# A change to a kernel

A Trainium2 kernel in Tile for eight cores. Each change is traced through the code before it is run; then its result is given, and at the end why.

## The inputs

From the reference program:

~~~python
D_MODEL = 1024
BATCH = 1
SEQ = 256
DEPTH = 2
CHUNK = 64
Q_BLOCK = 128
ATTN_HEADS = 4
ATTN_WIDTH = D_MODEL // 2
ATTN_HEAD_DIM = ATTN_WIDTH // (2 * ATTN_HEADS)
POOL_WINDOWS = (2, 4, 8, 16)
POOL_GROUPS = len(POOL_WINDOWS)
POOL_WIDTH = D_MODEL // 4
POOL_GROUP_DIM = POOL_WIDTH // POOL_GROUPS
LRU_WIDTH = D_MODEL // 4
LRU_BLOCKS = 4
LRU_BLOCK_DIM = LRU_WIDTH // LRU_BLOCKS
LRU_C = 8.0
CONV_WIDTH = 4
MIX_WIDTH = ATTN_WIDTH + POOL_WIDTH + LRU_WIDTH
IN_WIDTH = 3 * ATTN_WIDTH + POOL_WIDTH + 2 * LRU_WIDTH
IN_SPLITS = (ATTN_WIDTH, 2 * ATTN_WIDTH, 3 * ATTN_WIDTH,
             3 * ATTN_WIDTH + POOL_WIDTH, 3 * ATTN_WIDTH + POOL_WIDTH + LRU_WIDTH)
D_FF = ((8 * D_MODEL // 3 + 127) // 128) * 128
N_EXPERTS = 8
TOP_K = 2
MOE_BLOCK = 256
LN_EPS = 1e-5
HEAD_NORM_EPS = 1e-5
kernel_name = 'hybrid_diffattn_pool_rglru_moe_deepnorm'
~~~

The reference program's inputs, by name, type and shape, before any split over the cores:

~~~text
x: bfloat16 [1, 256, 1024]
w_in: bfloat16 [2, 1024, 2304]
w_out: bfloat16 [2, 1024, 1024]
attn_lambda: bfloat16 [2, 4, 64]
attn_subln_g: bfloat16 [2, 128]
pool_w: bfloat16 [2, 4, 64, 64]
pool_scale: bfloat16 [2, 256]
conv_w: bfloat16 [2, 4, 256]
conv_b: bfloat16 [2, 256]
lru_wa: bfloat16 [2, 4, 64, 64]
lru_ba: bfloat16 [2, 256]
lru_wi: bfloat16 [2, 4, 64, 64]
lru_bi: bfloat16 [2, 256]
lru_lambda: bfloat16 [2, 256]
ln1_g: bfloat16 [2, 1024]
ln1_b: bfloat16 [2, 1024]
ln2_g: bfloat16 [2, 1024]
ln2_b: bfloat16 [2, 1024]
ffn_w_gate: bfloat16 [1, 1024, 2816]
ffn_w_up: bfloat16 [1, 1024, 2816]
ffn_w_down: bfloat16 [1, 2816, 1024]
router_w: bfloat16 [1, 1024, 8]
moe_w_gate: bfloat16 [1, 8, 1024, 2816]
moe_w_up: bfloat16 [1, 8, 1024, 2816]
moe_w_down: bfloat16 [1, 8, 2816, 1024]
~~~

## The kernel

This version passes the check below. Parts that the changes do not touch are left out, as marked.

~~~python
import math
import concourse.tile as tile
import concourse.bass as bass
from concourse import mybir
A8 = ("core_a", "core_b", "hbm")
BF = mybir.dt.bfloat16
F32 = mybir.dt.float32
I32 = mybir.dt.int32
ACT = mybir.ActivationFunctionType
ALU = mybir.AluOpType
AX = mybir.AxisListType
GROUPS = [list(range(8))]
ALPHA = 4.0 ** 0.25
CAP = 128
LN_EPS = 1e-5
NEG = -1.0e30
def input_shard_spec():
    return {
        "w_out": (None, None, A8),
        "ffn_w_gate": (None, None, A8),
        "ffn_w_up": (None, None, A8),
        "ffn_w_down": (None, A8, None),
        "moe_w_gate": (None, A8, None, None),
        "moe_w_up": (None, A8, None, None),
        "moe_w_down": (None, A8, None, None),
    }
def kernel(tc, ins, outs):
# ... lines 28 to 32 left out
    grp = pid % 4
    def bcast(ap, n, axis=1):
        return ap
    import contextlib
    es = contextlib.ExitStack()
    with es:
        cst = es.enter_context(tc.sbuf_pool(name="cst", bufs=1))
        wp = es.enter_context(tc.sbuf_pool(name="wts", bufs=1))
        act = es.enter_context(tc.sbuf_pool(name="act", bufs=1))
        tmp = es.enter_context(tc.sbuf_pool(name="tmp", bufs=3))
        ps = es.enter_context(tc.psum_pool(name="ps", bufs=7))
        pw = es.enter_context(tc.psum_pool(name="pw", bufs=1))
        wbank = pw.tile([128, 512], F32, name="wbank")
        def bank(dt=F32, shape=None):
            t = ps.tile([128, 512] if dt == F32 else [128, 1024], dt, name="bank", tag="bank")
            return t
        s.preload_act_table_set("natural_log_exp_and_others")
        x_tok = act.tile([128, 2, 1024], BF, name="x_tok", tag="tok")
# ... lines 51 to 58 left out
        def after(d, *insts):
            for i_ in insts:
                tc.add_manual_dep(d.ins, i_.ins.name, mybir.DependencyInfo(mybir.DependencyClass.Sync, mybir.DependencyReason.DATA), reason="order of the loads")
            return d
        def load_w_in(l, *first):
            w_in_t.append(wp.tile([128, 8, 3, 128], BF, name=f"w_in{l}", tag="w_in", bufs=1))
            src = ins["w_in"][l].rearrange("(k p) c -> p k c", p=128)
            for j in range(3):
                off = c_s + a_s * (bases[j] - heads[j] - 256) + heads[j]
                off = nc.snap(off, engines=[mybir.EngineType.SP], min_val=0, max_val=2304 - 128)
                d = after(nc.sync.dma_start(out=w_in_t[l][:, :, j, :], in_=src[:, :, bass.ds(off, 128)]), *first)
            return d
        w_first = load_w_in(0)
        w_out_t = []
        def load_w_out(l, *first):
            w = wp.tile([128, 8, 128], BF, name=f"w_out{l}", tag=f"w_out{l}", bufs=1)
            src = ins["w_out"][l]
            after(nc.sync.dma_start(out=w[:, 0:4, :], in_=src[0:512, :].rearrange("(r p) d -> p r d", p=128)), *first)
            after(nc.sync.dma_start(out=w[0:64, 4:8, :], in_=src[768:1024, :].rearrange("(r p) d -> p r d", p=64)), *first)
            after(nc.sync.dma_start(out=w[64:128, 4:8, :], in_=src[512:768, :].rearrange("(r p) d -> p r d", p=64)), *first)
            w_out_t.append(w)
        prow = cst.tile([128, 128], BF, name="prow")
        v.memset(prow[:], 0.0)
        prow2 = cst.tile([64, 128], BF, name="prow2")
        goff = grp * 64
        lruw = cst.tile([64, 2, 3, 64], BF, name="lruw")
# ... lines 85 to 92 left out
        lam_in = cst.tile([128, 2, 4, 64], BF, name="lam_in")
# ... lines 94 to 97 left out
        fg = wp.tile([128, 8, 352], BF, name="fg", tag="fg")
        fu = wp.tile([128, 8, 352], BF, name="fu", tag="fu")
        fd = wp.tile([128, 3, 1024], BF, name="fd", tag="fd")
        after(nc.sync.dma_start(out=fg[:], in_=ins["ffn_w_gate"][0].rearrange("(k p) f -> p k f", p=128)), w_first)
        after(nc.sync.dma_start(out=fu[:], in_=ins["ffn_w_up"][0].rearrange("(k p) f -> p k f", p=128)), w_first)
        after(nc.sync.dma_start(out=fd[:, 0:2, :], in_=ins["ffn_w_down"][0][0:256].rearrange("(k p) f -> p k f", p=128)), w_first)
        fd_ld = after(nc.sync.dma_start(out=fd[0:96, 2, :], in_=ins["ffn_w_down"][0][256:352]), w_first)
        gb = cst.tile([128, 4, 128], BF, name="gb")
        wr_t = cst.tile([128, 8, 8], BF, name="wr_t")
        def load_late(first):
            for j, n in enumerate(("ln1_g", "ln1_b", "ln2_g", "ln2_b")):
                after(nc.sync.dma_start(out=gb[:, j, :], in_=ins[n][1, bass.ds(pid * 128, 128)].partition_broadcast(128)), first)
            after(nc.sync.dma_start(out=wr_t[:], in_=ins["router_w"][0].rearrange("(k p) e -> p k e", p=128)), first)
        mg = wp.tile([128, 8, 2816], BF, name="mg")
        mu = wp.tile([128, 8, 2816], BF, name="mu")
        md = wp.tile([128, 9, 1024], BF, name="md")
# ... lines 114 to 123 left out
        def stream(n, first):
            for _ in range(n):
                if bulk_i[0] >= len(bulk):
                    return
                o, i_ = bulk[bulk_i[0]]
                bulk_i[0] += 1
                after(nc.sync.dma_start(out=o, in_=i_), first)
        dmat = tmp.tile([128, 2, 256], F32, name="dmat", tag="ex", bufs=2)
        g.iota(dmat[:], pattern=[[-128, 2], [1, 256]], base=0, channel_multiplier=-1, allow_small_or_imprecise_dtypes=True)
        tcnt = tmp.tile([128, 256], F32, name="tcnt", tag="f256", bufs=7)
        g.iota(tcnt[:], pattern=[[1, 256]], base=1, channel_multiplier=0, allow_small_or_imprecise_dtypes=True)
        identf = cst.tile([128, 128], F32, name="identf")
        v.memset(identf[:], 1.0)
        g.affine_select(out=identf[:], in_=identf[:], pattern=[[-1, 128]], base=0, channel_multiplier=1, compare_op=ALU.is_equal, fill=0.0)
        ident = cst.tile([128, 128], BF, name="ident")
        v.tensor_copy(out=ident[:], in_=identf[:])
        onesm = cst.tile([128, 1], BF, name="onesm")
        v.memset(onesm[:], 1.0 / 1024)
        onesf = cst.tile([128, 128], F32, name="onesf")
        v.memset(onesf[:], 1.0)
        ones = cst.tile([128, 128], BF, name="ones")
        v.memset(ones[:], 1.0)
        triu = cst.tile([128, 128], BF, name="triu")
        v.memset(triu[:], 1.0)
        g.affine_select(out=triu[:], in_=triu[:], pattern=[[1, 128]], base=0, channel_multiplier=-1, compare_op=ALU.is_gt, fill=0.0)
        iota_c = cst.tile([128, 128], F32, name="iota_c")
        g.iota(iota_c[:], pattern=[[1, 128]], base=0, channel_multiplier=0, allow_small_or_imprecise_dtypes=True)
        qz = cst.tile([128, 2, 256], BF, name="qz")
        v.memset(qz[:], 0.0)
        mrow = cst.tile([128, 128], BF, name="mrow")
        v.memset(mrow[:], 0.0)
        v.memset(mrow[0:1, 0:64], 1.0)
        nrow = cst.tile([128, 128], BF, name="nrow")
        v.memset(nrow[:], 0.0)
        v.memset(nrow[0:1, 64:128], NEG)
        epsc = cst.tile([128, 1], F32, name="epsc")
        v.memset(epsc[:], 1e-5)
        onec = cst.tile([128, 1], F32, name="onec")
        v.memset(onec[:], 1.0)
        tinyc = cst.tile([128, 1], F32, name="tinyc")
        v.memset(tinyc[:], 1.0e-36)
        zpad = cst.tile([64, 260], BF, name="zpad")
        v.memset(zpad[:, 0:3], 0.0)
        def warm(n, rhs):
            for _ in range(n):
                pe.matmul(wbank[:, 0:256], ones[:], rhs, start=True, stop=True)
        hT = act.tile([128, 8, 256], BF, name="xT", tag="hT", bufs=1)
# ... lines 171 to 187 left out
        wtab = cst.tile([128, 4], F32, name="wtab")
        for i in range(4):
            v.memset(wtab[:, i:i + 1], float(2 << i))
        win = cst.tile([128, 1], F32, name="win")
        v.tensor_copy(out=win[:], in_=wtab[:, bass.ds(grp, 1)])
        g.tensor_scalar(out=tcnt[:], in0=tcnt[:], scalar1=win[:], scalar2=None, op0=ALU.min)
        after(s.activation(out=tcnt[:], in_=tcnt[:], func=ACT.Ln), xt_s)
        s.activation(out=tcnt[:], in_=tcnt[:], func=ACT.Exp, scale=-1.0)
        qmat = cst.tile([128, 2, 256], BF, name="qmat")
        for i in range(2):
            b1 = tmp.tile([128, 256], F32, name="b1", tag="f256", bufs=7)
# ... lines 199 to 205 left out
        par = cst.tile([128, 96], F32, name="par")
        s.copy(out=par[:, 64:84], in_=pps[:, 0:20])
        def P(i, p0=0, p1=128):
            return par[p0:p1, i:i + 1]
        L1G, L1B, L2G, L2B, CW, CB, BA, BI, LAM, PSC, SUB = 0, 16, 32, 48, 64, 72, 74, 76, 78, 80, 82
        lrug = cst.tile([64, 2, 4, 192], BF, name="lrug", tag="lrug", bufs=1)
        cbb = cst.tile([64, 2], BF, name="cbb")
        gbias = cst.tile([128, 2], F32, name="gbias")
        e_ = cst.tile([64, 8], F32, name="e_")
        u_ = cst.tile([64, 8], F32, name="u_")
        lsum = cst.tile([128, 2, 2], F32, name="lsum")
        drv = cst.tile([128, 16], F32, name="drv")
        def lru_params():
# ... lines 219 to 237 left out
            v.tensor_tensor(out=u_[:, 6:8], in0=u_[:, 6:8], in1=u_[:, 4:6], op=ALU.add)
            v.tensor_tensor(out=u_[:, 2:4], in0=u_[:, 2:4], in1=u_[:, 4:6], op=ALU.add)
            v.reciprocal(out=u_[:, 2:4], in_=u_[:, 2:4])
            v.tensor_tensor(out=u_[:, 6:8], in0=u_[:, 6:8], in1=u_[:, 2:4], op=ALU.mult)
            v.tensor_tensor(out=u_[:, 6:8], in0=u_[:, 6:8], in1=e_[:, 2:4], op=ALU.mult)
            v.tensor_scalar(out=e_[:, 0:2], in0=e_[:, 0:2], scalar1=0.0, scalar2=None, op0=ALU.max)
            e_done = v.tensor_tensor(out=e_[:, 0:2], in0=e_[:, 0:2], in1=u_[:, 6:8], op=ALU.add)
            v.tensor_scalar(out=drv[0:64, 0:2], in0=e_[:, 0:2], scalar1=-16.0, scalar2=None, op0=ALU.mult)
            v.tensor_scalar(out=drv[0:64, 2:4], in0=e_[:, 0:2], scalar1=-8.0, scalar2=None, op0=ALU.mult)
            v.tensor_scalar(out=drv[0:64, 4:6], in0=e_[:, 0:2], scalar1=16.0 * math.sqrt(0.5), scalar2=None, op0=ALU.mult)
            v.tensor_scalar(out=drv[64:128, 8:10], in0=par[64:128, PSC:PSC + 2], scalar1=-1.0, scalar2=None, op0=ALU.mult)
        def attn_params(first):
            linit = [0.8 - 0.6 * math.exp(-0.3 * l) for l in range(2)]
            for l in range(2):
                v.tensor_scalar(out=drv[:, 10 + l:11 + l], in0=P(SUB + l), scalar1=1.0 - linit[l], scalar2=None, op0=ALU.mult)
            lpr = tmp.tile([128, 2, 2, 64], F32, name="lpr", tag="f256", bufs=7)
            lv = lam_in[:].rearrange("p l (a b) d -> p l a b d", b=2)
            for l in range(2):
                after(v.tensor_tensor(out=lpr[:, l], in0=lv[:, l, :, 0, :], in1=lv[:, l, :, 1, :], op=ALU.mult), first)
            v.tensor_reduce(out=lsum[:], in_=lpr[:], axis=AX.X, op=ALU.add)
            s.activation(out=lsum[:], in_=lsum[:], func=ACT.Exp)
            for l in range(2):
                v.scalar_tensor_tensor(out=drv[:, 12 + l:13 + l], in0=lsum[:, l, 1:2], scalar=linit[l], in1=lsum[:, l, 0:1], op0=ALU.subtract, op1=ALU.subtract)
        gcol = cst.tile([128, 3, 8, 2], BF, name="gcol")
        aown = cst.tile([128, 8], F32, name="aown")
        def ln_params():
            pps2 = bank(BF)
            pe.transpose(pps2[:, 0:64], prow2[:], ident[0:64, 0:64])
            v.tensor_copy(out=par[:, 0:64], in_=pps2[:, 0:64])
            for n, (gi, bi) in enumerate(((L1G, L1B), (L2G, L2B), (L1G + 8, L1B + 8))):
                v.tensor_scalar(out=gcol[:, n, :, 0], in0=par[:, gi:gi + 8], scalar1=-1.0, scalar2=None, op0=ALU.mult)
                v.tensor_copy(out=gcol[:, n, :, 1], in_=par[:, bi:bi + 8])
            for n, c in enumerate((L1G, L1B, L2G, L2B)):
                v.tensor_scalar(out=aown[:, n:n + 1], in0=par[:, bass.ds(pid + c, 1)], scalar1=ALPHA, scalar2=None, op0=ALU.mult)
            for n, c in enumerate((L1G, L2G)):
                v.tensor_copy(out=aown[:, 4 + n:5 + n], in_=par[:, bass.ds(pid + c, 1)])
        csr = cst.tile([128, 1096], BF, name="csr")
        v.memset(csr[:], 0.0)
        srow = cst.tile([128, 256], BF, name="srow")
        v.memset(srow[:], 0.0)
        def fold(n, w, c0):
            M = w.shape[2]
            p = bank()
            for k in range(8):
                pe.matmul(p[0:2, 0:M], gcol[:, n, k, :], w[:, k, :], start=(k == 0), stop=(k == 7))
            s.copy(out=csr[0:2, c0:c0 + M], in_=p[0:2, 0:M])
        def allgather(out, in_, name):
            with tc.collective(replica_groups=GROUPS, shared_outs=[out], sems=1, stream=name) as cc:
                (r,) = cc.sems
                inc = cc.remote_dma_broadcast_einops(out, in_, remote_sem=r, repeat="R p f -> S p R f")
                cc.wait_inc(r, inc, acquire=[out])
        def alltoall(out, in_, name):
            with tc.collective(replica_groups=GROUPS, shared_outs=[out], sems=1, stream=name) as cc:
                (r,) = cc.sems
                inc = cc.remote_dma_broadcast_einops(out, in_, remote_sem=r, rearrange="R P S F -> S P R F")
                cc.wait_inc(r, inc, acquire=[out])
        def norm_stats(z, name, between):
            sp = bank()
            zsq = tmp.tile([128, 256], BF, name="zsq", tag="sq", bufs=2)
            s.activation(out=zsq[:], in_=z, func=ACT.Square)
            for i in range(2):
                pe.matmul(sp[:, i:i + 1], z[:, 128 * i:128 * i + 128], onesm[:], start=True, stop=True)
                pe.matmul(sp[:, 2 + i:3 + i], zsq[:, 128 * i:128 * i + 128], onesm[:], start=True, stop=True)
            s4 = tmp.tile([128, 4], F32, name="s4l")
            v.tensor_copy(out=s4[:, 0:2], in_=sp[:, 0:2])
            v.tensor_scalar(out=s4[:, 2:4], in0=sp[:, 2:4], scalar1=LN_EPS / 8, scalar2=None, op0=ALU.add)
            sall = act.tile([128, 8, 4], F32, name=f"sall_{name}")
            allgather(sall[:], s4[:], f"s{name}")
            between()
            return sall
        def stat_cols(sall, name):
            st = act.tile([128, 16], F32, name=f"st_{name}")
            v.tensor_reduce(out=st[:, 4:8], in_=sall[:].rearrange("p r c -> p c r"), axis=AX.X, op=ALU.add)
            v.scalar_tensor_tensor(out=st[:, 8:10], in0=st[:, 4:6], scalar=-1.0, in1=st[:, 4:6], op0=ALU.mult, op1=ALU.mult)
            v.tensor_tensor(out=st[:, 10:12], in0=st[:, 6:8], in1=st[:, 8:10], op=ALU.add)
            s.activation(out=st[:, 12:14], in_=st[:, 10:12], func=ACT.Ln)
            s.activation(out=st[:, 6:8], in_=st[:, 12:14], func=ACT.Exp, scale=-0.5)
            return st
        last_exp = [None]
        def table(name, first):
            return after(s.preload_act_table_set(name), first)
        def stat_rows(st, name, mean_too=True):
            cb = tmp.tile([128, 2, 2], BF, name="cb")
# ... lines 321 to 324 left out
            for i in range(2):
                pe.transpose(rp[0:2, 128 * i:128 * i + 128], cb[:, i, :], ident[:])
            v.tensor_copy(out=srow[0:2, :], in_=rp[0:2, 0:256])
            if not mean_too:
                return None
            bp = bank()
            mb = act.tile([128, 512], F32, name=f"mb_{name}", tag="mb", bufs=1)
            for j in (2, 3, 0, 1):
                dg = tmp.tile([128, 128], F32, name="dg", bufs=2)
                v.tensor_scalar(out=dg[:], in0=identf[:], scalar1=st[:, 4 + j:5 + j], scalar2=None, op0=ALU.mult)
                pe.matmul(bp[:, 128 * j:128 * j + 128], onesf[:], dg[:], start=True, stop=True)
                if j == 3:
                    s.copy(out=mb[:, 256:512], in_=bp[:, 256:512])
            s.copy(out=mb[:, 0:256], in_=bp[:, 0:256])
            return mb
        def residual(z, mb, n, name, first=None):
            r = act.tile([128, 256], F32, name=f"res_{name}", tag="res", bufs=1)
            r0 = g.tensor_tensor(out=r[:], in0=z[:], in1=mb[:, 0:256], op=ALU.subtract)
            if first is not None:
                after(r0, first)
            g.tensor_tensor(out=r[:], in0=r[:], in1=mb[:, 256:512], op=ALU.mult)
            g.tensor_scalar(out=r[:], in0=r[:], scalar1=aown[:, 2 * n:2 * n + 1], scalar2=aown[:, 2 * n + 1:2 * n + 2], op0=ALU.mult, op1=ALU.add)
            return r
        def scaled(res, n, name):
            rg = act.tile([128, 256], F32, name=f"rg_{name}", tag="resg", bufs=1)
            g.tensor_scalar(out=rg[:], in0=res, scalar1=aown[:, 4 + n:5 + n], scalar2=None, op0=ALU.mult)
            return rg
        def finish_z(zp, res, rg, n, name):
            z = act.tile([128, 256], BF, name=f"z_{name}", tag="z", bufs=2)
            zx = z
            if n is not None:
                zx = act.tile([128, 256], BF, name=f"zg_{name}", tag="zg", bufs=1)
                v.scalar_tensor_tensor(out=zx[:], in0=zp[:, 0:256], scalar=aown[:, 4 + n:5 + n], in1=rg[:], op0=ALU.mult, op1=ALU.add)
            else:
                v.tensor_tensor(out=z[:], in0=res, in1=zp[:, 0:256], op=ALU.add)
            zall = exchange_z(zx, name)
            if n is not None:
                v.tensor_tensor(out=z[:], in0=res, in1=zp[:, 0:256], op=ALU.add)
            return z, zall
        def exchange_z(z, name):
            zall = act.tile([128, 8, 256], BF, name=f"zall_{name}", tag="zall", bufs=2)
            allgather(zall[:], z[:], name)
            return zall
        def mixing(l, hT, kp, qp, stats=None):
            w = w_in_t[l]
            yT = act.tile([128, 256], BF, name="mix_yT")
            C0 = 704
            if stats is not None:
                st, mb = stats
                rb = mb[:, 256:512]
            def proj_T(dst, j, c0, c1):
                for k in range(8):
                    m = pe.matmul(dst[0:c1 - c0, 0:256], w[:, k, j, c0:c1], hT[:, k, :], start=(k == 0), stop=(k == 7 and stats is None))
                if stats is not None:
                    pe.matmul(dst[0:c1 - c0, 0:256], csr[:, C0 + 128 * j + c0:C0 + 128 * j + c1], srow[:], start=False, stop=True)
            def proj_tok(dst, j, c0, c1):
                n = c1 - c0
                for i in range(2):
                    for k in range(8):
                        pe.matmul(dst[:, n * i:n * i + n], hT[:, k, 128 * i:128 * i + 128], w[:, k, j, c0:c1], start=(k == 0), stop=(k == 7 and stats is None))
                    if stats is not None:
                        pe.matmul(dst[:, n * i:n * i + n], srow[:, 128 * i:128 * i + 128], csr[:, C0 + 128 * j + c0:C0 + 128 * j + c1], start=False, stop=True)
            if stats is not None:
                pe.matmul(kp[:, 0:256], csr[:, C0:C0 + 128], srow[:], start=False, stop=True)
                pe.matmul(qp[:, 0:256], csr[:, C0 + 128:C0 + 256], srow[:], start=False, stop=True)
            with tc.If(pid < 4) as cmp:
                vp = bank()
                kT = act.tile([128, 256], BF, name="mix_kT", tag="mix_kT", bufs=1)
                if stats is None:
                    v.tensor_copy(out=kT[:], in_=kp[:, 0:256])
                else:
                    v.tensor_tensor(out=kT[:], in0=kp[:, 0:256], in1=rb, op=ALU.mult)
                    rq = tmp.tile([128, 4], F32, name="rq")
                    v.tensor_scalar(out=rq[:, 0:2], in0=st[:, 6:8], scalar1=0.125, scalar2=None, op0=ALU.mult)
                    v.tensor_scalar(out=rq[:, 2:4], in0=st[:, 6:8], scalar1=-0.125, scalar2=None, op0=ALU.mult)
                s.copy(out=qz[0:64, 0, :], in_=qp[0:64, 0:256])
                v.tensor_copy(out=qz[64:128, 1, :], in_=qp[64:128, 0:256])
                order = (1, 0)
                sps, mxs, exs, pTs = {}, {}, {}, {}
                for b in order:
# ... lines 405 to 407 left out
                    for m in range(2):
                        pe.matmul(sps[b][:, m, :], qz[:, m, 128 * b:128 * b + 128], kT[:, 0:ke], start=True, stop=False)
                        pe.matmul(sps[b][:, m, ke - 128:ke], mrow[:], nrow[:], start=False, stop=True)
                proj_tok(vp, 2, 0, 128)
                warm(7, kT[:])
                vt = act.tile([128, 2, 128], BF, name="mix_vt", tag="mix_vt", bufs=1)
                for b in order:
                    mx = tmp.tile([128, 8], F32, name="mx")
                    mxs[b] = mx
                    v.tensor_reduce(out=mx[:, 0:2], in_=sps[b], axis=AX.X, op=ALU.max)
                    mxd = v.tensor_scalar(out=mx[:, 2:4], in0=mx[:, 0:2], scalar1=(-0.125 if stats is None else rq[:, 2 + b:3 + b]), scalar2=None, op0=ALU.mult)
                if l == 0:
                    attn_params(mxd)
                for b in order:
                    ke = 128 * (b + 1)
                    mx = mxs[b]
                    ex = tmp.tile([128, 2, 256], BF, name="ex", tag="exb", bufs=2)
# ... lines 425 to 427 left out
                for i in range(2):
                    if stats is None:
                        after(s.copy(out=vt[:, i, :], in_=vp[:, 128 * i:128 * i + 128]), exd)
                    else:
                        after(s.activation(out=vt[:, i, :], in_=vp[:, 128 * i:128 * i + 128], func=ACT.Copy, scale=st[:, 6 + i:7 + i]), exd)
                for b in order:
                    mx = mxs[b]
                    v.reciprocal(out=mx[:, 6:8], in_=mx[:, 4:6])
                    dgs = tmp.tile([128, 2, 128], BF, name="dgs", tag="dgs", bufs=4)
                    v.tensor_scalar(out=dgs[:, 0, :], in0=ident[:], scalar1=mx[:, 6:7], scalar2=None, op0=ALU.mult)
                    v.tensor_scalar(out=dgs[:, 1, :], in0=ident[:], scalar1=mx[:, 7:8], scalar2=drv[:, 12 + l:13 + l], op0=ALU.mult, op1=ALU.mult)
                    tp = bank()
                    for i in range(b + 1):
                        for m in range(2):
                            pe.matmul(tp[:, 128 * i:128 * i + 128], exs[b][:, m, 128 * i:128 * i + 128], dgs[:, m, :], start=(m == 0), stop=(m == 1))
                    pT = tmp.tile([128, 256], BF, name="pT", tag="pT", bufs=2)
                    pTs[b] = pT
                    if b == 1:
                        v.tensor_copy(out=pT[:, 0:256], in_=tp[:, 0:256])
                    else:
                        s.copy(out=pT[:, 0:128], in_=tp[:, 0:128])
                op_ = bank()
                rm = tmp.tile([128, 8], F32, name="rm", tag="mx")
                on = tmp.tile([128, 256], BF, name="on", tag="pd", bufs=2)
                sq = tmp.tile([128, 256], BF, name="sq", tag="sq", bufs=2)
# ... lines 453 to 462 left out
                s.activation(out=rm[:, 4:6], in_=rm[:, 2:4], func=ACT.Exp, scale=-0.5)
                tp = bank()
                for b in range(2):
                    dg2 = tmp.tile([128, 128], BF, name="dg2", bufs=2)
                    v.tensor_scalar(out=dg2[:], in0=ident[:], scalar1=rm[:, 4 + b:5 + b], scalar2=None, op0=ALU.mult)
                    pe.matmul(tp[:, 128 * b:128 * b + 128], on[:, 128 * b:128 * b + 128], dg2[:], start=True, stop=True)
                v.tensor_scalar(out=yT[:], in0=tp[:, 0:256], scalar1=drv[:, 10 + l:11 + l], scalar2=None, op0=ALU.mult)
            with cmp.Else():
                gp = bank()
                f64 = lambda nm: tmp.tile([64, 260], F32, name=nm, tag="f256", bufs=7)
                xpb = zpad
# ... lines 474 to 479 left out
                uT = act.tile([64, 256], BF, name="mix_uT", tag="mix_kT", bufs=1)
                s.copy(out=uT[:], in_=qp[0:64, 0:256])
                rp = bank()
                for j in range(4):
                    pe.matmul(rp[:, 0:256], lrug[:, l, j, 0:128], xpb[:, j:j + 256], start=(j == 0), stop=(j == 3))
                proj_T(gp, 2, 64, 128)
                xcp = bank()
                for j in range(4):
                    pe.matmul(xcp[0:64, 0:256], lrug[:, l, j, 128:192], xpb[:, j:j + 256], start=(j == 0), stop=(j == 3))
                th = act.tile([128, 256], F32, name="mix_th", tag="th")
                v.tensor_scalar(out=th[:], in0=rp[:, 0:256], scalar1=gbias[:, l:l + 1], scalar2=-44.0, op0=ALU.add, op1=ALU.max)
                xg = f64("mix_xg")[:, 0:256]
                if stats is None:
                    s.copy(out=xg[:], in_=gp[0:64, 0:256])
                else:
                    v.tensor_tensor(out=xg[:], in0=gp[0:64, 0:256], in1=rb[0:64, :], op=ALU.mult)
                s.activation(out=th[:], in_=th[:], func=ACT.Exp, scale=-1.0)
                s.activation(out=th[:], in_=th[:], func=ACT.Ln, scale=1.0, bias=onec[:])
                rv = f64("mix_rv")[:, 0:256]
                s.activation(out=rv[:], in_=th[0:64, :], func=ACT.Exp, scale=-1.0)
                a2 = f64("mix_a2")[:, 0:256]
                s.activation(out=a2[:], in_=rv[:], func=ACT.Exp, scale=drv[0:64, l:l + 1])
                hy = f64("mix_hy")[:, 0:256]
                s.activation(out=hy[:], in_=rv[:], func=ACT.Square, scale=drv[0:64, 4 + l:5 + l])
                iv = f64("mix_iv")[:, 0:256]
                s.activation(out=iv[:], in_=th[64:128, :], func=ACT.Exp, scale=-1.0)
                x2 = act.tile([64, 256], F32, name="mix_x2", tag="zg", bufs=1)
                s.activation(out=x2[:], in_=xg[:], func=ACT.Square, scale=math.sqrt(0.044715))
                av = f64("mix_av")[:, 0:256]
                yv = f64("mix_yv")[:, 0:256]
                v.tensor_scalar(out=yv[:], in0=rv[:], scalar1=drv[0:64, l:l + 1], scalar2=None, op0=ALU.mult)
                v.tensor_tensor(out=hy[:], in0=hy[:], in1=yv[:], op=ALU.add)
                v.scalar_tensor_tensor(out=a2[:], in0=a2[:], scalar=-1.0, in1=hy[:], op0=ALU.add, op1=ALU.min)
                v.tensor_tensor(out=a2[:], in0=a2[:], in1=yv[:], op=ALU.max)
                s.activation(out=a2[:], in_=a2[:], func=ACT.Ln, scale=-1.0, bias=tinyc[0:64, :])
                s.activation(out=a2[:], in_=a2[:], func=ACT.Exp, scale=0.5)
                s.activation(out=av[:], in_=rv[:], func=ACT.Exp, scale=drv[0:64, 2 + l:3 + l])
                v.scalar_tensor_tensor(out=x2[:], in0=x2[:], scalar=1.0, in1=xg[:], op0=ALU.add, op1=ALU.mult)
                v.tensor_scalar(out=x2[:], in0=x2[:], scalar1=-27.0, scalar2=None, op0=ALU.max)
                v.scalar_tensor_tensor(out=iv[:], in0=xcp[0:64, 0:256], scalar=P(CB + l, 0, 64), in1=iv[:], op0=ALU.add, op1=ALU.mult)
                v.tensor_tensor(out=a2[:], in0=a2[:], in1=iv[:], op=ALU.mult)
                hh = yv
                v.tensor_tensor_scan(out=hh[:], data0=av[:], data1=a2[:], initial=0.0, op0=ALU.mult, op1=ALU.add)
                s.activation(out=x2[:], in_=x2[:], func=ACT.Exp, scale=-2.0 * math.sqrt(2.0 / math.pi))
                s.activation(out=x2[:], in_=x2[:], func=ACT.Ln, scale=1.0, bias=onec[0:64, :])
# ... lines 525 to 528 left out
                for i in range(2):
                    pe.matmul(up[:, 64 * i:64 * i + 64], uT[:, 128 * i:128 * i + 128], lruw[:, l, 2, :], start=True, stop=True)
                ut = act.tile([128, 2, 64], BF, name="mix_ut", tag="mix_vt", bufs=1)
                for i in range(2):
                    if stats is None:
                        s.copy(out=ut[:, i, :], in_=up[:, 64 * i:64 * i + 64])
                    else:
                        s.activation(out=ut[:, i, :], in_=up[:, 64 * i:64 * i + 64], func=ACT.Copy, scale=st[:, 6 + i:7 + i])
# ... lines 537 to 542 left out
        def out_proj(l, yT, between):
            yall = act.tile([128, 8, 256], BF, name=f"yall{l}", tag="yall", bufs=1)
            allgather(yall[:], yT[:], f"y{l}")
            between()
            zp = bank()
            for r in range(8):
                pe.matmul(zp[:, 0:256], w_out_t[l][:, r, :], yall[:, r, :], start=(r == 0), stop=(r == 7))
            return zp
        xres0 = act.tile([128, 256], F32, name="xres0", tag="res", bufs=1)
# ... lines 552 to 554 left out
        stream(2, fd_ld)
        rg = scaled(xres0[:], 0, "a0")
        zp = out_proj(0, yT, lambda: fold(0, fg[:], 0))
        z, zall = finish_z(zp, xres0[:], rg, 0, "a0")
        fold(0, fu[:], 352)
        sall = norm_stats(z[:], "a0", lambda: warm(4, z[:]))
        FM = (128, 128, 96)
        gps = [bank() for _ in range(3)]
        firsts = []
        for f in range(3):
            M = FM[f]
            for k in range(8):
                firsts.append(pe.matmul(gps[f][0:M, 0:256], fg[:, k, 128 * f:128 * f + M], zall[:, k, :], start=(k == 0), stop=False))
        load_w_in(1, firsts[0])
        load_w_out(1, firsts[0])
        stream(4, firsts[0])
        st = stat_cols(sall, "a0")
        mb = stat_rows(st, "a0")
        rb = mb[:, 256:512]
        for f in range(3):
            M = FM[f]
            pe.matmul(gps[f][0:M, 0:256], csr[:, 128 * f:128 * f + M], srow[:], start=False, stop=True)
        tl = table("silu_and_others", last_exp[0])
        srs = []
        for f in range(3):
            M = FM[f]
            gs = tmp.tile([128, 260], F32, name="gs", tag="f256", bufs=7)[0:M, 0:256]
            v.tensor_tensor(out=gs, in0=gps[f][0:M, 0:256], in1=rb[0:M, :], op=ALU.mult)
            t = tmp.tile([128, 260], F32, name="t", tag="f256", bufs=7)[0:M, 0:256]
            sl = after(s.activation(out=t, in_=gs, func=ACT.Silu), tl)
            gs_last = g.tensor_tensor(out=t, in0=t, in1=rb[0:M, :], op=ALU.mult)
            srs.append(t)
        table("natural_log_exp_and_others", sl)
        hid = act.tile([128, 3, 256], BF, name="hid")
        for f in range(3):
            M = FM[f]
            ups = bank()
            for k in range(8):
                pe.matmul(ups[0:M, 0:256], fu[:, k, 128 * f:128 * f + M], zall[:, k, :], start=(k == 0), stop=False)
            pe.matmul(ups[0:M, 0:256], csr[:, 352 + 128 * f:352 + 128 * f + M], srow[:], start=False, stop=True)
            v.tensor_tensor(out=hid[0:M, f, :], in0=srs[f], in1=ups[0:M, 0:256], op=ALU.mult)
        res = residual(z, mb, 0, "a0", gs_last)
        rg = scaled(res[:], 1, "b0")
        fs = act.tile([128, 8, 256], BF, name="fs", tag="fs", bufs=1)
        for c in range(4):
            dp = bank()
            for cc in range(2):
                j = 2 * c + cc
                for f in range(3):
                    M = FM[f]
                    pe.matmul(dp[:, 256 * cc:256 * cc + 256], fd[0:M, f, 128 * j:128 * j + 128], hid[0:M, f, :], start=(f == 0), stop=(f == 2))
            o = fs[:, 2 * c:2 * c + 2, :].rearrange("p a t -> p (a t)")
            if c % 2 == 0:
                v.tensor_copy(out=o, in_=dp[:])
            else:
                s.copy(out=o, in_=dp[:])
        fr = act.tile([128, 8, 256], BF, name="fr", tag="yall", bufs=1)
        alltoall(fr[:], fs[:], "f0")
        fold(1, w_in_t[1][:].rearrange("p k j c -> p k (j c)"), 704)
        warm(4, fs[:, 7, :])
        zp = bank()
        for r in range(8):
            pe.matmul(zp[:, 0:256], ident[:], fr[:, r, :], start=(r == 0), stop=(r == 7))
        z, zall = finish_z(zp, res[:], rg, 1, "b0")
        sall = norm_stats(z[:], "b0", lambda: warm(12, z[:]))
        kp = bank()
        for k in range(8):
            m = pe.matmul(kp[:, 0:256], w_in_t[1][:, k, 0, :], zall[:, k, :], start=(k == 0), stop=False)
        qp = bank()
        for k in range(8):
            pe.matmul(qp[:, 0:256], w_in_t[1][:, k, 1, :], zall[:, k, :], start=(k == 0), stop=False)
        load_late(m)
        stream(7, m)
        st = stat_cols(sall, "b0")
        mb = stat_rows(st, "b0")
        yT = mixing(1, zall, kp, qp, (st, mb))
        fold(2, wr_t[:], 1088)
        for k in range(8):
            g.tensor_scalar(out=wr_t[:, k, :], in0=wr_t[:, k, :], scalar1=P(L1G + 8 + k), scalar2=None, op0=ALU.mult)
        res = residual(z, mb, 1, "b0")
        zp = out_proj(1, yT, lambda: warm(10, yT[:]))
        z, zall = finish_z(zp, res[:], None, None, "a1")
        sall = norm_stats(z[:], "a1", lambda: warm(12, z[:]))
        lps = [bank(), bank()]
        for i in range(2):
            for k in range(8):
                m = pe.matmul(lps[i][:, 0:8], zall[:, k, 128 * i:128 * i + 128], wr_t[:, k, :], start=(k == 0), stop=False)
        stream(99, m)
        tps = []
        for i in range(2):
            tp = bank(BF)
            tps.append(tp)
            for k in range(8):
                pe.transpose(tp[:, 128 * k:128 * k + 128], zall[:, k, 128 * i:128 * i + 128], ident[:])
        st = stat_cols(sall, "a1")
        stat_rows(st, "a1", mean_too=False)
        for i in range(2):
            pe.matmul(lps[i][:, 0:8], srow[:, 128 * i:128 * i + 128], csr[:, 1088:1096], start=False, stop=True)
        lg = act.tile([128, 2, 8], F32, name="lg")
        m8 = act.tile([128, 2, 8], F32, name="m8")
        mo = act.tile([128, 2], F32, name="mo")
        mob = act.tile([128, 2], BF, name="mob")
        for i in range(2):
            v.tensor_scalar(out=lg[:, i, :], in0=lps[i][:, 0:8], scalar1=st[:, 6 + i:7 + i], scalar2=None, op0=ALU.mult)
        for i in range(2):
            v.max(out=m8[:, i, :], in_=lg[:, i, :])
        for i in range(2):
            v.tensor_scalar(out=mob[:, i:i + 1], in0=lg[:, i, bass.ds(pid, 1)], scalar1=m8[:, i, 1:2], scalar2=None, op0=ALU.is_ge)
        po = bank()
        pe.matmul(po[:, 0:1], triu[:], mob[:, 0:1], start=True, stop=True)
        pe.matmul(po[:, 1:2], ones[:], mob[:, 0:1], start=True, stop=False)
        pe.matmul(po[:, 1:2], triu[:], mob[:, 1:2], start=False, stop=True)
        v.tensor_copy(out=mo[:], in_=mob[:])
        pos1 = act.tile([128, 2], F32, name="pos1")
        v.tensor_copy(out=pos1[:], in_=po[:, 0:2])
        pe.matmul(po[:, 4:5], ones[:], mob[:, 0:1], start=True, stop=False)
        pe.matmul(po[:, 4:5], ones[:], mob[:, 1:2], start=False, stop=True)
        cntc = act.tile([128, 1], I32, name="cntc")
        v.tensor_scalar(out=cntc[:], in0=po[:, 4:5], scalar1=1.0, scalar2=float(CAP), op0=ALU.max, op1=ALU.min)
        n_r = nc.tensor.value_load(cntc[0:1, 0:1], min_val=1, max_val=CAP)
        shp = nc.tensor.shape_register(0)
        pe.move_shape([shp], [[(1, n_r)]])
        so = act.tile([128, 2, 128], BF, name="so")
        for i in range(2):
            so_d = v.tensor_scalar(out=so[:, i, :], in0=iota_c[:], scalar1=pos1[:, i:i + 1], scalar2=mo[:, i:i + 1], op0=ALU.is_equal, op1=ALU.mult)
        ht = act.tile([128, 2, 1024], BF, name="h_tok", tag="tok")
        nmr = act.tile([128, 2], F32, name="nmr", tag="nmr", bufs=1)
        v.scalar_tensor_tensor(out=nmr[:], in0=st[:, 4:6], scalar=-1.0, in1=st[:, 6:8], op0=ALU.mult, op1=ALU.mult)
        for i in range(2):
            s.activation(out=ht[:, i, :], in_=tps[i][:], func=ACT.Identity, scale=st[:, 6 + i:7 + i], bias=nmr[:, i:i + 1])
        gt = act.tile([128, 2, 8], F32, name="gt")
        mk = act.tile([128, 2, 8], BF, name="mk")
        mkf = act.tile([128, 2, 8], F32, name="mkf")
        sc = act.tile([128, 2, 4], F32, name="sc")
        for i in range(2):
            after(v.tensor_scalar(out=mkf[:, i, :], in0=lg[:, i, :], scalar1=m8[:, i, 1:2], scalar2=None, op0=ALU.is_ge), so_d)
            v.tensor_copy(out=mk[:, i, :], in_=mkf[:, i, :])
            v.tensor_scalar(out=sc[:, i, 0:1], in0=m8[:, i, 0:1], scalar1=-1.0, scalar2=None, op0=ALU.mult)
            s.activation(out=sc[:, i, 1:2], in_=m8[:, i, 1:2], func=ACT.Exp, bias=sc[:, i, 0:1])
            s.activation(out=sc[:, i, 2:3], in_=sc[:, i, 1:2], func=ACT.Ln, scale=1.0, bias=onec[:])
            v.tensor_tensor(out=sc[:, i, 3:4], in0=sc[:, i, 0:1], in1=sc[:, i, 2:3], op=ALU.subtract)
            gt_x = s.activation(out=gt[:, i, :], in_=lg[:, i, :], func=ACT.Exp, bias=sc[:, i, 3:4])
            v.tensor_tensor(out=gt[:, i, :], in0=gt[:, i, :], in1=mkf[:, i, :], op=ALU.mult)
        xg = act.tile([128, 8, 128], BF, name="xg", tag="th")
        for h in range(2):
            gp = bank()
            for kk in range(4):
                k = 4 * h + kk
                for i in range(2):
                    gat = pe.matmul(gp[:, 128 * kk:128 * kk + 128], ht[:, i, 128 * k:128 * k + 128], so[:, i, :], start=(i == 0), stop=(i == 1))
            for kk in range(4):
                k = 4 * h + kk
                gi, bi = P(L1G + 8 + k), P(L1B + 8 + k)
                if kk % 2 == 0:
                    xg_v = v.tensor_scalar(out=xg[:, k, :], in0=gp[:, 128 * kk:128 * kk + 128], scalar1=gi, scalar2=bi, op0=ALU.mult, op1=ALU.add)
                else:
                    xg_s = s.activation(out=xg[:, k, :], in_=gp[:, 128 * kk:128 * kk + 128], func=ACT.Identity, scale=gi, bias=bi)
        pp = bank()
        after(pe.matmul(pp[:, 0:8], triu[:], mk[:, 0, :], start=True, stop=True), gat)
        pe.matmul(pp[:, 8:16], ones[:], mk[:, 0, :], start=True, stop=False)
        pe.matmul(pp[:, 8:16], triu[:], mk[:, 1, :], start=False, stop=True)
        pos = act.tile([128, 2, 8], F32, name="pos")
        s.copy(out=pos[:], in_=pp[:, 0:16].rearrange("p (i e) -> p i e", i=2))
        tl = after(table("silu_and_others", gt_x), xg_s)
        xres = act.tile([128, 2, 128], F32, name="xres", tag="res", bufs=1)
        for i in range(2):
            after(g.tensor_tensor(out=xres[:, i, :], in0=ht[:, i, bass.ds(pid * 128, 128)], in1=gb[:, 0, :], op=ALU.mult), xg_v)
            g.tensor_tensor(out=xres[:, i, :], in0=xres[:, i, :], in1=gb[:, 1, :], op=ALU.add)
            g.tensor_scalar(out=xres[:, i, :], in0=xres[:, i, :], scalar1=ALPHA, scalar2=None, op0=ALU.mult)
        mds = {}
        c = 9
        for (pool, n, tag) in ((act, 2, "hT"), (wp, 1, "w_out0"), (wp, 2, "fu"), (wp, 3, "fd"), (wp, 3, "w_in"), (wp, 1, "w_out1"), (cst, 1, "lrug")):
            o = pool.tile([128, n, 1024], BF, name=f"md{c}", tag=tag, bufs=1)
            after(nc.sync.dma_start(out=o[:], in_=dsrc[:, c:c + n, :]), m)
            for j in range(n):
                mds[c + j] = o[:, j, :]
            c += n
        def mdt(f):
            return md[:, f, :] if f < 9 else mds[f]
        gub = [(bank(), bank()) for _ in range(2)]
        y0, y1 = bank(), bank()
        cbk = bank(BF)
        for b2 in gub:
            for b in b2:
                after(v.memset(b[:], 0.0), so_d)
        hm = wp.tile([128, 22, 128], BF, name="hm", tag="fg")
        ge = act.tile([128, 8, 256], BF, name="ge", tag="fs", bufs=1)
        sgs = {}
        def one_hot(e):
            sgs[e] = sg = tmp.tile([128, 2, 128], BF, name="sg", tag="dgs", bufs=4)
            for i in range(2):
                v.tensor_scalar(out=sg[:, i, :], in0=iota_c[:], scalar1=pos[:, i, e:e + 1], scalar2=gt[:, i, e:e + 1], op0=ALU.is_equal, op1=ALU.mult)
        def combine(e):
            c0 = 256 * (e % 4)
            for i in range(2):
                pe.transpose(cbk[:, c0 + 128 * i:c0 + 128 * i + 128], sgs[e][:, i, :], ident[:])
            s.copy(out=ge[:, e, :], in_=cbk[:, c0:c0 + 256])
        for f0 in range(0, 22, 4):
            n = min(4, 22 - f0)
            gps, ups = gub[f0 // 4 % 2]
            for (dst, w) in ((gps, mg), (ups, mu)):
                for ff in range(n):
                    f = f0 + ff
                    for k in range(8):
                        pe.matmul(dst[:, 128 * ff:128 * ff + 128].shape_from_register(shp), w[:, k, 128 * f:128 * f + 128], xg[:, k, :].shape_from_register(shp), start=(k == 0), stop=(k == 7))
            nn = 128 * n
            if 4 <= f0 < 20:
                combine(f0 // 2 - 2)
                combine(f0 // 2 - 1)
            if f0 < 16:
                one_hot(f0 // 2)
                one_hot(f0 // 2 + 1)
            t = tmp.tile([128, 512], F32, name="tm", tag="ex", bufs=2)
            sl = after(s.activation(out=t[:, 0:nn], in_=gps[:, 0:nn], func=ACT.Silu), tl)
            v.tensor_tensor(out=hm[:, f0:f0 + n, :].rearrange("p f c -> p (f c)"), in0=t[:, 0:nn], in1=ups[:, 0:nn], op=ALU.mult)
        for f in range(22):
            for (j, y) in ((0, y0), (1, y1)):
                pe.matmul(y[:], hm[:, f, :], mdt(f)[:, 512 * j:512 * j + 512], start=(f == 0), stop=(f == 21))
        table("natural_log_exp_and_others", sl)
        ys = act.tile([128, 8, 128], BF, name="ys", tag="mb")
        v.tensor_copy(out=ys[:, 0:4, :].rearrange("p a b -> p (a b)"), in_=y0[:])
        s.copy(out=ys[:, 4:8, :].rearrange("p a b -> p (a b)"), in_=y1[:])
        yr = act.tile([128, 8, 128], BF, name="yr")
        alltoall(yr[:], ys[:], "m1")
        warm(10, ys[:, 6:8, :].rearrange("p a b -> p (a b)"))
        zt = bank()
        for i in range(2):
            for e in range(8):
                pe.matmul(zt[:, 128 * i:128 * i + 128], ge[:, e, 128 * i:128 * i + 128], yr[:, e, :], start=(e == 0), stop=(e == 7))
        z2 = act.tile([128, 2, 128], F32, name="z2", tag="zg", bufs=1)
        st = act.tile([128, 4], F32, name="stf")
        jk = tmp.tile([128, 260], F32, name="jk", tag="f256", bufs=7)[:, 0:128]
        for i in range(2):
            v.scalar_tensor_tensor(out=z2[:, i, :], in0=xres[:, i, :], scalar=1.0, in1=zt[:, 128 * i:128 * i + 128], op0=ALU.mult, op1=ALU.add, accum_out=st[:, i:i + 1])
            s.activation(out=jk[:], in_=z2[:, i, :], func=ACT.Square, accum_out=st[:, 2 + i:3 + i])
        sp4 = act.tile([128, 4], F32, name="sp4", tag="s4f", bufs=1)
        v.tensor_scalar(out=sp4[:, 0:2], in0=st[:, 0:2], scalar1=1.0 / 1024, scalar2=None, op0=ALU.mult)
        v.tensor_scalar(out=sp4[:, 2:4], in0=st[:, 2:4], scalar1=1.0 / 1024, scalar2=LN_EPS / 8, op0=ALU.mult, op1=ALU.add)
        sall = act.tile([128, 8, 4], F32, name="sall")
        allgather(sall[:], sp4[:], "s1")
        z2g = act.tile([128, 2, 128], F32, name="z2g", tag="resg", bufs=1)
        for i in range(2):
            g.tensor_tensor(out=z2g[:, i, :], in0=z2[:, i, :], in1=gb[:, 2, :], op=ALU.mult)
        sf = stat_cols(sall, "fin")
        nmf = act.tile([128, 2], F32, name="nmf", tag="nmr", bufs=1)
        v.scalar_tensor_tensor(out=nmf[:], in0=sf[:, 4:6], scalar=-1.0, in1=sf[:, 6:8], op0=ALU.mult, op1=ALU.mult)
        yo = act.tile([128, 2, 128], BF, name="yo", tag="z", bufs=2)
        oall = act.tile([128, 2, 8, 128], BF, name="oall", tag="yall", bufs=1)
        for i in range(2):
            v.scalar_tensor_tensor(out=z2g[:, i, :], in0=z2g[:, i, :], scalar=sf[:, 6 + i:7 + i], in1=gb[:, 3, :], op0=ALU.mult, op1=ALU.add)
            v.scalar_tensor_tensor(out=yo[:, i, :], in0=gb[:, 2, :], scalar=nmf[:, i:i + 1], in1=z2g[:, i, :], op0=ALU.mult, op1=ALU.add)
            allgather(oall[:, i], yo[:, i, :], f"o{i}")
            nc.sync.dma_start(out=outs[0][0, 128 * i:128 * i + 128, :].rearrange("p (r d) -> p r d", r=8), in_=oall[:, i])
~~~

## The check

Each version is built for the chip and then run in the instruction-level simulator with its race detector on. The run must end, and the outputs must be finite and agree with the reference within bounds. A version can fail by a data race, a semaphore race, a deadlock, NaN or inf, wrong values, a read of memory that it has not written, or a refusal by the build. The simulator fills memory that was never written with NaN and refuses most reads of bytes that still belong to an earlier tile. Tile gives a tile its slot at its first write; tiles of one tag take their slots in the order in which the code first writes them, while other ready work may be reordered; a deadlock over slots is found when the kernel is built. The race detector takes semaphore waits and drains, with what follows from them, as order. Queue order serves between TensorE's matmuls and transposes, except in the row-tile case below; on another engine it does not order a compute instruction's write after an earlier compute instruction's read, whatever the distance. It also counts as data races, when nothing orders them, two engines on one PSUM bank and 32-partition quadrant, reads included; two matmuls from different row tiles of one tiling mode into one bank and quadrant; and two Pool instructions in which different Q7 cores both read or both write the same 16 partitions, the cores being counted from each operand's start partition. A wait on an engine's compute instruction covers its earlier compute instructions. Most reads of SBUF or PSUM bytes last written under another tensor's name are refused, padding included.

## Change 1, to the kernel above

~~~diff
--- before.py
+++ after.py
@@ -585,7 +585,7 @@
             gs_last = g.tensor_tensor(out=t, in0=t, in1=rb[0:M, :], op=ALU.mult)
             srs.append(t)
         table("natural_log_exp_and_others", sl)
-        hid = act.tile([128, 3, 256], BF, name="hid")
+        hid = act.tile([128, 4, 256], BF, name="hid", tag="hid", bufs=1)
         for f in range(3):
             M = FM[f]
             ups = bank()
@@ -713,7 +713,11 @@
         after(pe.matmul(pp[:, 0:8], triu[:], mk[:, 0, :], start=True, stop=True), gat)
         pe.matmul(pp[:, 8:16], ones[:], mk[:, 0, :], start=True, stop=False)
         pe.matmul(pp[:, 8:16], triu[:], mk[:, 1, :], start=False, stop=True)
+        pe.matmul(pp[:, 16:24], ones[:], mk[:, 0, :], start=True, stop=False)
+        pe.matmul(pp[:, 16:24], ones[:], mk[:, 1, :], start=False, stop=True)
+        most = act.tile([128, 1], I32, name="most")
         pos = act.tile([128, 2, 8], F32, name="pos")
+        v.tensor_reduce(out=most[:], in_=pp[:, 16:24], axis=AX.X, op=ALU.max)
         s.copy(out=pos[:], in_=pp[:, 0:16].rearrange("p (i e) -> p i e", i=2))
         tl = after(table("silu_and_others", gt_x), xg_s)
         xres = act.tile([128, 2, 128], F32, name="xres", tag="res", bufs=1)
@@ -781,6 +785,50 @@
         for i in range(2):
             for e in range(8):
                 pe.matmul(zt[:, 128 * i:128 * i + 128], ge[:, e, 128 * i:128 * i + 128], yr[:, e, :], start=(e == 0), stop=(e == 7))
+        most_r = nc.values_load(most[0:1, 0:1], min_val=0, max_val=256)
+        with tc.If(most_r > CAP):
+            B = [bank() for _ in range(4)]
+            tp = bank(BF)
+            iota2 = tmp.tile([128, 128], F32, name="iota2", tag="dg", bufs=2)
+            g.iota(iota2[:], pattern=[[1, 128]], base=CAP, channel_multiplier=0, allow_small_or_imprecise_dtypes=True)
+            so2 = act.tile([128, 2, 128], BF, name="so2", tag="zg", bufs=1)
+            for i in range(2):
+                v.tensor_scalar(out=so2[:, i, :], in0=iota2[:], scalar1=pos1[:, i:i + 1], scalar2=mo[:, i:i + 1], op0=ALU.is_equal, op1=ALU.mult)
+            xg2 = act.tile([128, 8, 128], BF, name="xg2", tag="th")
+            for k in range(8):
+                gp = B[k % 2]
+                for i in range(2):
+                    pe.matmul(gp[:, 0:128], ht[:, i, 128 * k:128 * k + 128], so2[:, i, :], start=(i == 0), stop=(i == 1))
+                v.tensor_scalar(out=xg2[:, k, :], in0=gp[:, 0:128], scalar1=P(L1G + 8 + k), scalar2=P(L1B + 8 + k), op0=ALU.mult, op1=ALU.add)
+            hm2 = wp.tile([128, 22, 128], BF, name="hm2", tag="fg")
+            for f in range(22):
+                gu = B[f % 2]
+                for (c, w) in ((0, mg), (128, mu)):
+                    for k in range(8):
+                        pe.matmul(gu[:, c:c + 128], w[:, k, 128 * f:128 * f + 128], xg2[:, k, :], start=(k == 0), stop=(k == 7))
+                t2 = tmp.tile([128, 128], F32, name="t2", tag="dg", bufs=2)
+                s.activation(out=t2[:], in_=gu[:, 0:128], func=ACT.Silu)
+                v.tensor_tensor(out=hm2[:, f, :], in0=t2[:], in1=gu[:, 128:256], op=ALU.mult)
+            ys2 = act.tile([128, 8, 128], BF, name="ys2", tag="mb")
+            for j in range(2):
+                yb = B[2 + j]
+                for f in range(22):
+                    pe.matmul(yb[:], hm2[:, f, :], mdt(f)[:, 512 * j:512 * j + 512], start=(f == 0), stop=(f == 21))
+                v.tensor_copy(out=ys2[:, 4 * j:4 * j + 4, :].rearrange("p a b -> p (a b)"), in_=yb[:])
+            ge2 = act.tile([128, 8, 256], BF, name="ge2", tag="fs", bufs=1)
+            for e in range(8):
+                for i in range(2):
+                    sg2 = tmp.tile([128, 128], BF, name="sg2", tag="dg2", bufs=2)
+                    v.tensor_scalar(out=sg2[:], in0=iota2[:], scalar1=pos[:, i, e:e + 1], scalar2=gt[:, i, e:e + 1], op0=ALU.is_equal, op1=ALU.mult)
+                    pe.transpose(tp[:, 128 * i:128 * i + 128], sg2[:], ident[:])
+                s.copy(out=ge2[:, e, :], in_=tp[:, 0:256])
+            yr2 = act.tile([128, 8, 128], BF, name="yr2", tag="hid", bufs=1)
+            alltoall(yr2[:], ys2[:], "m2")
+            zt2 = B[0]
+            for i in range(2):
+                for e in range(8):
+                    pe.matmul(zt2[:, 128 * i:128 * i + 128], ge2[:, e, 128 * i:128 * i + 128], yr2[:, e, :], start=(e == 0), stop=(e == 7))
+            v.tensor_tensor(out=xres[:].rearrange("p i d -> p (i d)"), in0=xres[:].rearrange("p i d -> p (i d)"), in1=zt2[:, 0:256], op=ALU.add)
         z2 = act.tile([128, 2, 128], F32, name="z2", tag="zg", bufs=1)
         st = act.tile([128, 4], F32, name="stf")
         jk = tmp.tile([128, 260], F32, name="jk", tag="f256", bufs=7)[:, 0:128]
~~~

### Trace

1. The hunks, in order.
   - Hunk 1: `hid` goes from [128, 3, 256] to [128, 4, 256] BF, with tag "hid" and one slot.
   - Hunk 2: two matmuls form a group in `pp[:, 16:24]`. A new tile `most` (I32) is written by a VectorE `tensor_reduce` of those columns.
   - Hunk 3: `values_load` of `most`, then `tc.If(most_r > CAP)`. Inside are five PSUM banks, tiles under the tags "dg", "dg2", "zg", "th", "fg", "mb", "fs" and "hid", a collective "m2", and an in-place add to `xres`.

2. Hunk 1, the bytes. `hid` was 3·256·2 = 1536 B per partition and is now 2048 B. `yr2` is 8·128·2 = 2048 B, so it fits the tag. Every read of `hid` stays at f = 0..2 and at `0:M`, so the fourth plane is never read as `hid`.

3. Space. `most` adds about 32 B, so growth is about 544 B.
   - wts: 2·45056 + 18432 + 5632 + 5632 + 6144 + 6144 + 2·2048 = 136192.
   - cst, printed tiles: about 15580.
   - act, printed tiles: about 39780 before the change. The large ones are "zall" 8192, and "tok", "hT", "yall" and "fs" at 4096 each.
   - tmp: about 20580, with "f256" about 7390 and "ex" 4096.
   - The sum is about 212130, and about 212670 after the change. The Trainium skill's SBUF page gives about 208 KiB usable, which is 212992 B.
   - The printed tiles still fit, by a few hundred bytes at most. Any tile in the left-out lines would count against that, and none can be assumed. The question stays open as a narrow margin, not as a fault.

4. Hunk 2, the matmul group. `pp[:, 16:24]` opens with `start=True` after the group on 8:16 has stopped. On the PSUM page `first_mm` clears the written bits of the bank, not its data. Columns 0:16 therefore keep their values and nothing accumulates on them later. The second matmul finds the bits of 16:24 set and adds. Each row holds the count of chosen tokens per expert over both halves, in every partition because `ones` is all ones.

5. Does `tensor_reduce` collide with the `s.copy` of `pp[:, 0:16]`? VectorE and ScalarE both read one bank. The accesses are on one tile, and Tile serializes any same-bank pair of two engines within a tensor. That orders the two reads.

6. Is the int32 output of the reduction legal? The source is fp32 in PSUM, a single tensor input, and the destination is SBUF. The op is max, so nothing accumulates in low precision, and counts up to 256 are exact. `cntc` is likewise an I32 tile written by VectorE from PSUM. No printed line or page refuses the form.

7. `nc.values_load(most[0:1, 0:1], min_val=0, max_val=256)`. Partition 0 is written by the reduction under the name `most`. The range covers 256 tokens. The register feeds a branch like that of `tc.If(pid < 4)`.

8. Do all cores take the same branch? `mk` comes from `lg` and `m8`. These are built from `zall` and `sall`, both gathered, and from `wr_t` and `csr`, loaded or folded without `pid` on the printed lines. Every core should hold the same `mk`, hence the same `most`. "m2" then runs on all eight or on none.

9. Is the branch taken in the check? The earlier version has only slots 0..127 per expert and gives right values. A count above 128 would drop a token's contribution there. The mean count is 256·2/8 = 64. The check data therefore most likely leave the branch untaken. The body must still build.

10. PSUM slots. Seven slots share tag "bank". At the If, `zt` is live, since it is read by the `z2` step. `y0`, `y1`, `cbk` and the four of `gub` have had their last readers. B takes four and `tp` one, so 4 + 1 + 1 = 6 of 7. First writes come in the order B[0], B[1], B[2], B[3], `tp`, the same as the calls.

11. Tag "dg", two slots. `iota2` holds one until the last `sg2`. The 22 `t2` tiles share the tag. Does `t2` at f = 1 need the slot of `iota2`?
    - f = 0 takes the free slot. Its last reader is the product into `hm2[:, 0, :]`.
    - f = 1 can take that same slot once it is released, and f = 21 does likewise.
    - Tile allocates from a free pool, so `iota2` need not move. A strict rotation would have made `t2` at f = 1 wait for the last reader of `iota2`, but the scheduler is described as taking free slots.

12. The other tags.
    - "zg": `so2` follows `zg_b0`, and `z2` is written after the block, past the last reader of `so2`.
    - "th": `xg2` follows `xg`, last read by the `gub` matmuls.
    - "fg": `hm2` follows `hm`, last read by the `y0`/`y1` matmuls.
    - "mb": `ys2` follows `ys`, last read by "m1" and `warm`.
    - "fs": `ge2` follows `ge`, read for `zt`.
    - "hid": `yr2` follows `hid`, long finished.
    - None of the old tiles is used after the block.

13. The arithmetic inside. `iota2` starts at CAP, so `so2` and `sg2` pick positions 128..255. `ht`, `pos1`, `mo`, `pos` and `gt` keep their own slots. `mdt(f)` still names live tiles. Rebinding `c`, `w`, `gp` and `tp` harms nothing, because later lines do not use the old values. Pool writes only `iota2`, in SBUF.

14. After the block. With the branch skipped, `xres` keeps its Pool-written value and `z2` is computed as before. With no Else, Tile must keep its counts balanced on both paths, and a lone If is a documented form. The collective inside a conditional has no printed counterpart. Its send and `wait_inc` both sit within the block, and by step 8 the cores agree.

15. Activation tables. `Silu` in the block follows a preload of the logarithm set. The Trainium skill's ScalarE page says a compiler pass puts a load before every activation that needs one. With the branch skipped, `Silu` does not run.

16. Weighing. No certain fault appears. The open risks are the tight space of step 3, the collective inside the If, and the slots of "dg". The riskiest new access on the executed path is the VectorE read of `pp[:, 16:24]` beside the ScalarE read, closed by bank-level dependencies within a tile. The forecast is a pass, with a build or slot failure as the main alternative.

Verdict before the run: it passes the check (chance of passing: 64 in 100).

### Result

The version passed the check.

## Why change 1 passed

A near version deadlocked:

~~~text
concourse.bass_interp.DeadlockException: Deadlock detected!
Tile bank_1928 (needed by I-1921, BassTileConditionalBlock from kernel.py::789) is waiting for a slot of tag 'bank' (without tag= or offset=, a tile's tag is its name) of pool 'ps' (bufs=7); only 1 of that tag's slots is held (by bank_1890), but this control-flow block can't start until as many are free as its body uses.
If the tiles on a line above must be live at the same time, raise bufs= for their tag or give some of them another tag.
Core 0, ins I-2542, InstTensorScalarPtr from kernel.py::835 deadlocked waiting for instruction I-2538, InstTensorTensor from kernel.py::830 to complete in instruction I-2542
[cut]
~~~

From that version to this one:

~~~diff
--- before.py
+++ after.py
@@ -788,4 +788,6 @@
         most_r = nc.values_load(most[0:1, 0:1], min_val=0, max_val=256)
         with tc.If(most_r > CAP):
+            B = [bank() for _ in range(4)]
+            tp = bank(BF)
             iota2 = tmp.tile([128, 128], F32, name="iota2", tag="dg", bufs=2)
             g.iota(iota2[:], pattern=[[1, 128]], base=CAP, channel_multiplier=0, allow_small_or_imprecise_dtypes=True)
@@ -795,5 +797,5 @@
             xg2 = act.tile([128, 8, 128], BF, name="xg2", tag="th")
             for k in range(8):
-                gp = bank()
+                gp = B[k % 2]
                 for i in range(2):
                     pe.matmul(gp[:, 0:128], ht[:, i, 128 * k:128 * k + 128], so2[:, i, :], start=(i == 0), stop=(i == 1))
@@ -801,5 +803,5 @@
             hm2 = wp.tile([128, 22, 128], BF, name="hm2", tag="fg")
             for f in range(22):
-                gu = bank()
+                gu = B[f % 2]
                 for (c, w) in ((0, mg), (128, mu)):
                     for k in range(8):
@@ -810,5 +812,5 @@
             ys2 = act.tile([128, 8, 128], BF, name="ys2", tag="mb")
             for j in range(2):
-                yb = bank()
+                yb = B[2 + j]
                 for f in range(22):
                     pe.matmul(yb[:], hm2[:, f, :], mdt(f)[:, 512 * j:512 * j + 512], start=(f == 0), stop=(f == 21))
@@ -816,5 +818,4 @@
             ge2 = act.tile([128, 8, 256], BF, name="ge2", tag="fs", bufs=1)
             for e in range(8):
-                tp = bank(BF)
                 for i in range(2):
                     sg2 = tmp.tile([128, 128], BF, name="sg2", tag="dg2", bufs=2)
@@ -824,5 +825,5 @@
             yr2 = act.tile([128, 8, 128], BF, name="yr2", tag="hid", bufs=1)
             alltoall(yr2[:], ys2[:], "m2")
-            zt2 = bank()
+            zt2 = B[0]
             for i in range(2):
                 for e in range(8):
~~~

The place that could break is the bank count of the new `If`. `zt` is written before the block and read after it by the `z2` step, so it keeps one of the seven slots of tag "bank" throughout. Six remain.

The message gives the rule: a "control-flow block can't start until as many are free as its body uses". `B = [bank() for _ in range(4)]` and `tp = bank(BF)` make the body use five tiles, whatever the trip counts of its loops. Five plus `zt` is six of seven.

The near version called `bank()` inside the loops: 8 for `gp`, 22 for `gu`, 2 for `yb`, 8 for `tp` and 1 for `zt2`, 41 tiles in all. The body could not start with six slots free, so it used all seven, likely through the recycling of these tiles. The message says "only 1 of that tag's slots is held (by bank_1890)", which must be `zt`: of that tag's printed tiles, only `zt` is written before the block and read after it. Six free slots did not suffice, and the holder's last reader comes after the block. The block waited on a slot that only later code frees. Tile found this while building, so no program existed.

Nothing printed shows whether the check's data take the branch.

On a chip. No chip run of this version is shown, and a pass in the simulator leaves that open.

The trace in hindsight. Step 10 decided it: "4 + 1 + 1 = 6 of 7" with `zt` live, though it did not state that the whole body's slots must be free before the block starts.

Step 12 is false in "`so2` follows `zg_b0`". `mixing(1, ...)` runs after `finish_z` for "b0" and writes `mix_x2` under "zg", so `so2` follows that tile; it too is finished.

The sums of step 3 recount. It and step 8 leave left-out lines open, step 14 leaves the collective inside the `If` open, and step 9 guesses that the branch is untaken.

The pass settles the space, the "dg" slots of step 11 and the build of "m2" inside the `If`. The join pads the other path's count, so a skipped arm leaves nothing waiting.

To carry over. When an `If` body is added that takes tiles of a pool used around it, count the slots the whole body uses, loops included but at most `bufs`, plus every tile of that tag written before and read after the block and not used in it, against `bufs`.
